# A change to a kernel

A Trainium2 kernel in raw Bass. Each change is traced through the code before it is run; then its result is given, and at the end why.

## The inputs

From the reference program:

~~~python
D_MODEL = 1024
BATCH = 1
SEQ = 256
DEPTH = 2
DEC_BATCH = 8
DEC_SEQ = 4
PAST_LEN = 2048
PAGE_SIZE = 128
SSD_HEAD_DIM = 64
SSD_INNER = D_MODEL
SSD_HEADS = SSD_INNER // SSD_HEAD_DIM
SSD_GROUPS = 2
SSD_HPG = SSD_HEADS // SSD_GROUPS
SSD_STATE = 128
SSD_CONV = 4
SSD_CHUNK = 128
SSD_CONV_DIM = SSD_INNER + 2 * SSD_GROUPS * SSD_STATE
SSD_IN = SSD_INNER + SSD_CONV_DIM + SSD_HEADS
RWKV_HEAD_DIM = 64
RWKV_DIM = D_MODEL
RWKV_HEADS = RWKV_DIM // RWKV_HEAD_DIM
RWKV_DECAY_LORA = 64
RWKV_A_LORA = 64
RWKV_GATE_LORA = 128
RWKV_IN = 3 * RWKV_DIM + RWKV_DECAY_LORA + RWKV_A_LORA + RWKV_GATE_LORA
RWKV_LN_EPS = 64e-5
MLA_HEADS = 8
MLA_NOPE = 128
MLA_ROPE = 64
MLA_QK = MLA_NOPE + MLA_ROPE
MLA_V = 128
MLA_Q_RANK = 512
MLA_KV_RANK = 256
MLA_IN = MLA_Q_RANK + MLA_KV_RANK + MLA_ROPE
MLA_OUT = MLA_HEADS * MLA_V
ROPE_BASE = 10000.0
Q_BLOCK = 128
IN_DIM = SSD_IN + RWKV_IN + MLA_IN
N_BRANCH = 3
D_FF = 2816
FFN_CONV = 3
NORM_EPS = 1e-6
~~~

The reference program's inputs, by name, type and shape:

~~~text
x_prompt: float32 [1, 256, 1024]
x_sample: float32 [8, 4, 1024]
cache_kv_latent: float32 [2, 160, 128, 256]
cache_k_rope: float32 [2, 160, 128, 64]
page_table: int32 [8, 16]
state_ssm: float32 [2, 8, 16, 64, 128]
state_ssm_conv: float32 [2, 8, 3, 1536]
state_rwkv: float32 [2, 8, 16, 64, 64]
state_rwkv_shift: float32 [2, 8, 3328]
state_ffn_conv: float32 [2, 8, 2, 5632]
norm_mix_g: float32 [2, 1024]
w_in: float32 [2, 1024, 6736]
ssd_conv_w: float32 [2, 4, 1536]
ssd_conv_b: float32 [2, 1536]
ssd_dt_bias: float32 [2, 16]
ssd_a_log: float32 [2, 16]
ssd_d: float32 [2, 16]
ssd_norm_g: float32 [2, 1024]
rwkv_shift_mu: float32 [2, 3328]
rwkv_w0: float32 [2, 1024]
rwkv_w_up: float32 [2, 64, 1024]
rwkv_a0: float32 [2, 1024]
rwkv_a_up: float32 [2, 64, 1024]
rwkv_g_up: float32 [2, 128, 1024]
rwkv_k_k: float32 [2, 1024]
rwkv_k_a: float32 [2, 1024]
rwkv_r_k: float32 [2, 16, 64]
rwkv_ln_g: float32 [2, 1024]
rwkv_ln_b: float32 [2, 1024]
mla_q_a_g: float32 [2, 512]
mla_w_q_b: float32 [2, 512, 8, 192]
mla_kv_a_g: float32 [2, 256]
mla_w_kb: float32 [2, 256, 8, 128]
mla_w_vb: float32 [2, 256, 8, 128]
mla_q_norm_g: float32 [2, 192]
mla_k_norm_g: float32 [2, 192]
w_gate: float32 [2, 1024, 3072]
b_gate: float32 [2, 3072]
w_o_ssd: float32 [2, 1024, 1024]
w_o_rwkv: float32 [2, 1024, 1024]
w_o_mla: float32 [2, 1024, 1024]
w_out: float32 [2, 1024, 1024]
norm_ffn_g: float32 [2, 1024]
ffn_w_up: float32 [2, 1024, 5632]
ffn_conv_w: float32 [2, 3, 5632]
ffn_conv_b: float32 [2, 5632]
ffn_w_down: float32 [2, 2816, 1024]
~~~

## The kernel

This version passes the check below. Parts that the changes do not touch are left out, as marked.

~~~python
from contextlib import ExitStack
import numpy as np
import concourse.bass as bass
from concourse import mybir
F32 = mybir.dt.float32
I32 = mybir.dt.int32
F32R = mybir.dt.float32r
ALU = mybir.AluOpType
ACT = mybir.ActivationFunctionType
AX = mybir.AxisListType
ds = bass.ds
P = 128
D = 1024
DT = D // P
SEQ = 256
DEPTH = 2
NB = 8
NS = 4
NSAM = NB * NS
T = SEQ + NSAM
# ... lines 21 to 23 left out
SSD_HEADS, SSD_GROUPS, SSD_STATE = 16, 2, 128
SSD_CONV_DIM = D + 2 * SSD_GROUPS * SSD_STATE
CT = SSD_CONV_DIM // P
SSD_IN = D + SSD_CONV_DIM + SSD_HEADS
RWKV_IN = 3 * D + 256
RT = RWKV_IN // P
HEADS, NOPE, ROPE, QRANK, KVRANK = 8, 128, 64, 512, 256
QK = NOPE + ROPE
D_FF = 2816
FT = D_FF // P
# ... lines 34 to 36 left out
OFF_RWKV = SSD_IN
OFF_MLA = SSD_IN + RWKV_IN
CH = 64
RING = 3
BANK = 512
PARAM_ROWS = [
    [("norm_mix_g", 8), ("rwkv_shift_mu", 26), ("rwkv_w0", 8), ("rwkv_a0", 8), ("rwkv_k_k", 8),
     ("rwkv_k_a", 8), ("rwkv_r_k", 8), ("rwkv_ln_g", 8), ("rwkv_ln_b", 8), ("b_gate", 24),
     ("norm_ffn_g", 8)],
    [("ssd_conv_w", 48), ("ssd_conv_b", 12), ("ssd_norm_g", 8), ("mla_q_a_g", 4),
     ("mla_kv_a_g", 2), ("ffn_conv_b", 44)],
# ... lines 48 to 50 left out
PCOL = {}
# ... lines 52 to 54 left out
        PCOL[_name] = (_t * P + _at, _n)
# ... lines 56 to 60 left out
CCOL = {}
# ... lines 62 to 69 left out
        at, n = CCOL[name]
# ... lines 71 to 91 left out
    inv = np.float32(10000.0) ** (-np.arange(32, dtype=np.float32) / np.float32(32))
    cos, sin = np.zeros((P, 96), np.float32), np.zeros((P, 96), np.float32)
    for n, (first, rows) in enumerate(TOK):
# ... lines 95 to 120 left out
    def __init__(self, eng, sem, base=0):
        self.eng, self.sem, self.base, self.n = eng, sem, base, 0
# ... lines 123 to 129 left out
    def col(self, name, j=0, n=None, rows=P):
        at, width = CCOL[name]
        return self.const[0:rows, at + j:at + (width if n is None else j + n)]
    def par(self, name, j=0, n=1):
        at, width = PCOL[name]
        return self.params[:, at + j:at + j + n]
# ... lines 136 to 139 left out
        sp = " ".join(names)
        first = f"(l {names[0]})" if names else "l"
        return s.rearrange(f"l {sp} -> {first} {' '.join(names[1:])}")
class Stage:
# ... lines 144 to 152 left out
    def sem(self, name):
        s = self.nc.alloc_semaphore(name + self.tag)
        self.sems.append(s)
        return s
    def sb(self, name, shape, dt=F32):
        return self.ctx.enter_context(self.nc.sbuf_tensor(name + self.tag, shape, dt))
    def ps(self, name, shape, dt=F32):
        return self.ctx.enter_context(self.nc.psum_tensor(name + self.tag, shape, dt))
    def block(self):
        return self.nc.Block(no_gpsimd_drain=True)
# ... lines 163 to 178 left out
def load_x(nc, k):
    with Stage(nc) as st:
        x_tm = st.sb("x_tm", [P, 3, D])
        banks = st.ps("x_banks", [P, 8, BANK])
        loaded, transposed, copied = st.sem("x_loaded"), st.sem("x_transposed"), st.sem("x_copied")
        with st.block() as block:
            @block.sync
            def _(sp):
                sp.dma_start(k.const[:, :], k.d["const"]).then_inc(loaded, 16)
                sp.dma_start(x_tm[:, 0:2, :], k.d["x_prompt"].rearrange("o (n p) d -> p (o n) d", p=P)).then_inc(loaded, 16)
                sp.dma_start(x_tm[0:NSAM, 2, :], k.d["x_sample"].rearrange("b t d -> (b t) d")).then_inc(loaded, 16)
            @block.tensor
            def _(pe):
                pe.wait_ge(loaded, 48)
                for d in range(DT):
                    for n, (first, rows) in enumerate(TOK):
                        last = nc.tensor.transpose(banks[:, d, first:first + rows],
                                                   x_tm[0:rows, n, d * P:(d + 1) * P], k.col("ident", 0, rows, rows))
                    last.then_inc(transposed, 1)
            @block.vector
            def _(dve):
# ... lines 200 to 305 stand in the diff
    at = (turn * RING + slot) * width + first_col
    sp.dma_start(ring[:, slot, :].rearrange("p (t n) -> p t n", n=width),
                 w[:, ds(at, width)].rearrange("(t p) n -> p t n", p=P)).then_inc(loaded[slot], 16)
def round_unit(nc, act, ring, heads, loaded, multiplied, rounded, turn, slot, first, per=16, tiles=DT * 2):
    act.wait_ge(loaded[slot], (turn + 1) * per)
    if not first:
        act.wait_ge(multiplied, (turn - 1) * RING + (slot + 1))
    nc.scalar.copy(heads[:, slot, 0:tiles * P], ring[:, slot, 0:tiles * P]).then_inc(rounded, 1)
def rest_unit(ops, eng, ring, heads, rests, rounded, split, turn, slot, tiles=DT * 2):
    eng.wait_ge(rounded, turn * RING + (slot + 1))
    ops.tensor_tensor(rests[:, slot, 0:tiles * P], ring[:, slot, 0:tiles * P],
                            heads[:, slot, 0:tiles * P].bitcast(F32), ALU.subtract).then_inc(split, 1)
def product(nc, out, wh, wl, xh, xl, start, stop):
    nc.tensor.matmul(out, wh, xh, start=start, stop=False)
    nc.tensor.matmul(out, wh, xl, start=False, stop=False)
    return nc.tensor.matmul(out, wl, xh, start=False, stop=stop)
def ahead(turn, slot):
# ... lines 323 to 423 stand in the diff
        wa_up = st.sb("wa_up", [P, D])
        g_up = st.sb("g_up", [P, D])
# ... lines 426 to 432 left out
        banks = st.ps("prep_banks", [P, 8, BANK])
# ... lines 434 to 442 left out
        summed, before, to_end = st.sem("decay_sums_ready"), st.sem("sum_before_ready"), st.sem("sum_to_end_ready")
# ... lines 444 to 447 left out
            def _(sp):
                sp.dma_start(wa_up[0:64, :], k.ldram("rwkv_w_up")).then_inc(up_in, 16)
                sp.dma_start(wa_up[64:128, :], k.ldram("rwkv_a_up")).then_inc(up_in, 16)
                sp.dma_start(g_up[:, :], k.ldram("rwkv_g_up")).then_inc(up_in, 16)
# ... lines 452 to 509 left out
                nc.gpsimd.tensor_tensor(rk[:, :, :], rk[:, :, :], bc(k.par("rwkv_r_k", 0, DT), T), ALU.mult).then_inc(bonus_in, 1)
# ... lines 511 to 566 left out
        Ln = st.sb("L_level", [P, 4, 4, P])
# ... lines 568 to 580 left out
        banks = st.ps("tile_banks", [P, 8, BANK])
        S = k.Sbd
        made, kept = st.sem("pair_products_made"), st.sem("pair_products_kept")
# ... lines 584 to 629 left out
                        last = nc.tensor.transpose(banks[:, q, i * P:(i + 1) * P], Ln[:, q, i, :], k.col("ident"))
# ... lines 631 to 698 left out
                        last = nc.tensor.transpose(banks[:, 6 + t // 4, t % 4 * P:(t % 4 + 1) * P], S[:, t, :], k.col("ident"))
# ... lines 700 to 755 left out
                    nc.vector.tensor_tensor(X[:, q, :, :], Ln[:, q, :, :], m("ident"), ALU.add).then_inc(x_kept, 1)
                    dve.wait_ge(z_made, q + 1)
                    nc.vector.tensor_tensor(Y[:, q, :, :], bank(q), m("ident"), ALU.add).then_inc(y_kept, 1)
# ... lines 759 to 788 left out
                def _(sp):
                    sp.wait_ge(st_kept, 2)
                    sp.dma_start(k.ldram("p_rwkv").rearrange("o (t h) v k -> (o h v) t k", h=2), state_rows[:, :, :]).then_inc(st_out, 16)
                    sp.wait_ge(st_out, 16)
def rwkv_norm(nc, k):
    with Stage(nc) as st:
        y, sq = st.sb("y_centred", [P, 2, D]), st.sb("y_squares", [P, 2, D])
        mean, var = st.sb("head_mean", [P, 2, 16]), st.sb("head_var", [P, 2, 16])
        banks = st.ps("y_banks", [P, 4, BANK])
        centred, squared, summed, inverse, normed, turned, step = (st.sem(n) for n in (
            "y_centred", "y_squared", "squares_summed", "inverse_root", "y_normed", "y_turned", "dve_step"))
# ... lines 800 to 838 left out
                        last = nc.tensor.transpose(banks[:, 2 * n + t // 4, t % 4 * P:(t % 4 + 1) * P], y[:, n, t * P:(t + 1) * P], k.col("ident"))
# ... lines 840 to 843 left out
        ring = st.sb("mla_w", [P, 4, DT, 256])
        heads, rests = st.sb("mla_w_heads", [P, 2, DT, 256], F32R), st.sb("mla_w_rests", [P, 2, DT, 256], F32R)
        sq = st.sb("mla_sq", [P, 6, T])
        inv = st.sb("mla_inv", [P, 2, T])
# ... lines 848 to 850 left out
        banks = st.ps("mla_banks", [P, 8, BANK])
        loaded = [st.sem(f"weights_loaded{i}") for i in range(4)]
        rounded, split, kv_in = st.sem("weights_rounded"), st.sem("weights_split"), st.sem("w_kb_w_vb_loaded")
        made, kept, squared = st.sem("products_made"), st.sem("products_kept"), st.sem("squared")
        summed, inverse, scaled = st.sem("summed"), st.sem("inverse_root"), st.sem("scaled")
        turned, lat_kept, step = st.sem("transposed"), st.sem("latent_rows_ready"), st.sem("dve_step")
        rotated, back, back_kept, stored = st.sem("rotated"), st.sem("kpe_turned_back"), st.sem("kpe_T_ready"), st.sem("stored")
# ... lines 858 to 892 left out
                        last = nc.tensor.matmul(banks[:, n, 0:T], k.col("ones"), sq[:, t, :], start=t == t0, stop=t == t1 - 1)
# ... lines 894 to 896 left out
                    last = nc.tensor.transpose(banks[0:rows, 2, n * ROPE:(n + 1) * ROPE], kpeT[:, first:first + rows], k.col("ident", 0, ROPE, ROPE))
# ... lines 898 to 906 left out
                    last = nc.tensor.transpose(banks[0:ROPE, 5, first:first + rows], k.kpe_tm[0:rows, n, :], k.col("ident", 0, rows, rows))
# ... lines 908 to 968 left out
        sq = st.sb("qk_sq", [P, 2, HEADS, QK])
        rot = st.sb("q_rope_products", [P, 4, HEADS, 32])
        gain = st.sb("qk_gain", [P, QK])
        ss = st.sb("qk_sumsq", [P, 2, HEADS])
        banks = st.ps("qkv_banks", [P, 8, BANK])
        loaded, made, step = st.sem("weights_loaded"), st.sem("rows_made"), st.sem("dve_step")
        q_kept, k_kept, v_kept = st.sem("q_kept"), st.sem("k_kept"), st.sem("v_kept")
        q_rope, squared, summed, inverse, normed = (st.sem(n) for n in ("q_rotated", "squared", "summed", "inverse_root", "normed"))
        turned, t_kept = st.sem("bank_turned"), st.sem("bank_kept")
# ... lines 978 to 983 left out
            def _(sp):
                sp.dma_start(w_q[:, :, :], k.ldram("mla_w_q_b").rearrange("(t p) h e -> p t (h e)", p=P)).then_inc(loaded, 16)
# ... lines 986 to 1110 left out
        rows = st.sb("sample_rows", [NSAM, 6, D])
        banks = st.ps("attn_banks", [P, 8, BANK])
        row_turned, row_kept, rows_out = st.sem("rows_turned"), st.sem("rows_kept"), st.sem("rows_stored")
# ... lines 1114 to 1116 left out
        normed, turned, t_kept, out, o_kept, step = (st.sem(n) for n in ("probs_normed", "probs_turned", "probs_T_ready", "head_made", "head_kept", "dve_step"))
# ... lines 1118 to 1120 left out
            def _(sp):
                sp.wait_ge(row_kept, 12)
                sp.dma_start(k.d["scratch_vec"].rearrange("t n d -> t n d"), rows[:, :, :]).then_inc(rows_out, 16)
                sp.wait_ge(rows_out, 16)
# ... lines 1125 to 1141 left out
                            last = nc.tensor.transpose(banks[0:NSAM, 6 + g % 2, i * P:(i + 1) * P], k.samT[:, g // 2, 4 * (g % 2) + i, :], k.col("ident"))
# ... lines 1143 to 1149 left out
                        last = nc.tensor.transpose(banks[:, 2 + b, j * P:(j + 1) * P], s[:, b, j * P:(j + 1) * P], k.col("ident"))
# ... lines 1151 to 1229 left out
        sq = st.sb("new_key_sq", [NSAM, HEADS * NOPE])
# ... lines 1231 to 1233 left out
        banks = st.ps("absorb_banks", [P, 8, BANK])
        turned, t_kept, made, qa_kept = st.sem("kb_turned"), st.sem("kb_T_kept"), st.sem("qa_made"), st.sem("qa_kept")
# ... lines 1236 to 1239 left out
            def _(sp):
                sp.dma_start(k.pages[:, :], k.d["page_table"].rearrange("b (o n) -> o (b n)", o=1)).then_inc(page_in, 16)
                sp.wait_ge(page_in, 16)
# ... lines 1243 to 1308 left out
def rwkv_sample_pool(nc, k, pool, step):
# ... lines 1310 to 1314 left out
    R, W, K, V, KK, KKA = range(6)
# ... lines 1316 to 1410 left out
            def _(pool):
                pool.wait_ge(rows_back, 16 * (6 * NB + 1))
                assert rwkv_sample_pool(nc, k, pool, pool_step) == POOL_STEPS
# ... lines 1414 to 1616 left out
            def _(act):
                act.wait_ge(v_ready, 1)
                nc.scalar.activation(stat2[:, :], stat2[:, :], ACT.Ln, bias=k.col("rwkv_eps"), scale=1.0 / 64).then_inc(inverse, 1)
                act.wait_ge(inverse, 1)
                nc.scalar.activation(stat2[:, :], stat2[:, :], ACT.Exp, scale=-0.5).then_inc(inverse, 1)
# ... lines 1622 to 1630 left out
            def _(pe):
                pe.wait_ge(back, 16)
                for t in range(DT):
                    last = nc.tensor.transpose(bank[:, t * NSAM:(t + 1) * NSAM], rows[:, t * P:(t + 1) * P], k.col("ident", 0, NSAM, NSAM))
                last.then_inc(turned, 1)
def ssd_project(nc, k):
    G, NZ, NU = 2, 4, 10
# ... lines 1638 to 1976 left out
            def _(sp):
                for b in range(NB):
                    sp.dma_start(k.ldram("s_ssm")[b:b + 1].rearrange("b (t h) p n -> (b h p) t n", h=2), k.ssm_nat[:, b, :, :]).then_inc(h_out, 16)
                sp.wait_ge(h_out, 16 * NB)
# ... lines 1981 to 1997 left out
            def _(dve):
                dve.wait_ge(inverse, 3)
                for d in range(DT):
                    nc.vector.scalar_tensor_tensor(k.yT[:, d, :], k.yT[:, d, :], k.par("ssd_norm_g", d), inv[:, d // 4, :], ALU.mult, ALU.mult)
def merge(nc, k):
    N = 3 * DT
    NU = N + DT // 2
    wg = k.ldram("w_gate")
    with Stage(nc) as st:
# ... lines 2007 to 2017 left out
        with st.block() as block:
# ... lines 2019 to 2078 left out
            def _(dve):
# ... lines 2080 to 2088 left out
                for u in range(N):
# ... lines 2090 to 2098 left out
                    ps = banks[:, 2 * (u % 4) + 1, 0:T]
# ... lines 2100 to 2112 left out
def ffn(nc, k):
    W = 2 + SEQ + NB * (2 + NS)
    HT, ND = FT // 2, 2 * DT
    wu = k.ldram("ffn_w_up")
    with Stage(nc) as st:
# ... lines 2118 to 2125 stand in the diff
        rows = st.sb("conv_last_rows", [2 + 2 * NB, 3, BANK])
        banks = st.ps("ffn_banks", [P, 8, BANK])
        loaded = [st.sem(f"weights_loaded{r}") for r in range(RING)]
        rounded, split, act_rounded, act_split = (st.sem(n) for n in ("weights_rounded", "weights_split", "product_rounded", "product_split"))
        made, freed, convolved, silu_done, unit_done = (st.sem(n) for n in ("unit_made", "unit_evacuated", "unit_convolved", "silu_ready", "unit_done"))
# ... lines 2131 to 2136 stand in the diff
        last2 = last_T[:, :, :].rearrange("p (g t) c -> p g t c", g=2)
        state2 = k.fconv_T[:, :, :].rearrange("p (g t) c -> p g t c", g=2)
        with st.block() as block:
            @block.sync
            def _(sp):
                def unit(i, r, first):
# ... lines 2143 to 2156 left out
            def _(pool):
                def unit(i, r, first):
                    rest_unit(nc.gpsimd, pool, ring, heads, rests, rounded, split, i, r)
                rounds(pool, FT, RING, unit)
                for u in range(FT, FT + ND):
# ... lines 2162 to 2167 stand in the diff
                        pe.wait_ge(freed, (i - 1) * RING + r + 1)
                    for g in range(2):
                        for t in range(DT):
# ... lines 2171 to 2196 left out
            def _(act):
                def silu(u, r):
                    act.wait_ge(convolved, u + 1)
                    nc.scalar.activation(gate[:, r, 0:W - 2], acc[:, r, 0, 0:W - 2], ACT.Silu).then_inc(silu_done, 1)
                def round_product(u, r):
                    act.wait_ge(unit_done, u + 1)
# ... lines 2203 to 2209 stand in the diff
                    if isinstance(i, int) and u + 2 >= FT:
                        heads_of(*ahead(i, r), tiles=HT)
                    else:
# ... lines 2213 to 2216 left out
                    src = banks[:, 2 * r:2 * r + 2, :]
# ... lines 2218 to 2229 left out
                for u in range(FT, FT + ND):
# ... lines 2231 to 2233 left out
                    if 0 <= q < 11:
# ... lines 2235 to 2240 left out
                        act.dma_start(k.ldram("p_ffn_conv").rearrange("o j c -> (o j) c")[:, c], rows[0:2, q % 3, :]).then_inc(stored[q % 3], 16)
                        act.dma_start(k.ldram("s_ffn_conv").rearrange("b j c -> (b j) c")[:, c], rows[2:2 + 2 * NB, q % 3, :]).then_inc(stored[q % 3], 16)
                for r in range(3):
                    act.wait_ge(stored[r], 32 * len(range(r, 11, 3)))
            @block.vector
# ... lines 2246 to 2251 stand in the diff
                    one = (slice(None), ds(u, 1), slice(None))
                    nc.vector.tensor_tensor(al[one].rearrange("p o t -> p (o t)"), prod[:, r, :],
                                            ah[one].bitcast(F32).rearrange("p o t -> p (o t)"), ALU.subtract).then_inc(act_split, 1)
# ... lines 2255 to 2259 left out
                def unit(i, r, first):
# ... lines 2261 to 2268 left out
                    for j in range(3):
                        for g in range(2):
                            at = PCOL["ffn_conv_w01"][0] + j * 2 * FT if j < 2 else PCOL["ffn_conv_w2"][0]
                            tap = k.params[:, ds(u + (at + g * FT), 1)]
                            bias = k.params[:, ds(u + (PCOL["ffn_conv_b"][0] + g * FT), 1)]
# ... lines 2274 to 2295 left out
def store_x(nc, k):
    with Stage(nc) as st:
        x_tm = st.sb("x_tm", [P, 3, D])
        banks = st.ps("x_banks", [P, 6, BANK])
        turned, kept, stored = st.sem("x_turned"), st.sem("x_rows_ready"), st.sem("x_stored")
        with st.block() as block:
            @block.tensor
            def _(pe):
                for n, (first, rows) in enumerate(TOK):
                    for d in range(DT):
                        last = nc.tensor.transpose(banks[0:rows, 2 * n + d // 4, d % 4 * P:(d % 4 + 1) * P], k.xT[:, d, first:first + rows], k.col("ident"))
                    last.then_inc(turned, 1)
            @block.vector
            def _(dve):
                for n, (first, rows) in enumerate(TOK):
                    dve.wait_ge(turned, n + 1)
                    nc.vector.tensor_copy(x_tm[0:rows, n, :], banks[0:rows, 2 * n:2 * n + 2, :].rearrange("p a n -> p (a n)")).then_inc(kept, 1)
            @block.sync
            def _(sp):
                sp.wait_ge(kept, 3)
# ... lines 2316 to 2337 stand in the diff
            rwkv_prepare(nc, k)
            k.Sbd = sb("state_T", [P, DT, P])
# ... lines 2340 to 2371 left out
        with ExitStack() as sd:
# ... lines 2373 to 2375 left out
            k.ssm_T, k.ssm_nat = sb("prompt_ssm_T", [P, D]), sb("ssm_native", [P, NB, DT, P])
            zero(nc, k.ssm_T)
            for tile in range(3):
# ... lines 2379 to 2385 stand in the diff
        with st.block() as block:
            @block.vector
            def _(dve):
                nc.vector.memset(buf[:, :], 0.0)
def hybrid_trunk(nc, dram):
    k = Kit(nc, dram)
    with ExitStack() as ctx:
        def sb(name, shape, dt=F32):
            return ctx.enter_context(nc.sbuf_tensor(name, shape, dt))
# ... lines 2395 to 2445 left out
~~~

## The check

Each version is built for the chip and then run in the instruction-level simulator with its race detector on. The run must end, and the outputs must be finite and agree with the reference within bounds. A version can fail by a data race, a semaphore race, a deadlock, NaN or inf, wrong values, a read of memory that it has not written, or a refusal by the build. The simulator fills memory that was never written with NaN and refuses most reads of bytes that still belong to an earlier tile.

## Change 1, to the kernel above

~~~diff
--- before.py
+++ after.py
@@ -200,106 +200,6 @@
                 for d in range(DT):
                     dve.wait_ge(transposed, d + 1)
                     nc.vector.tensor_copy(k.xT[:, d, :], banks[:, d, 0:T]).then_inc(copied, 1)
-def load_params(nc, k):
-    with Stage(nc) as st:
-        rows = st.sb("param_rows", [P, 4, P])
-        shift_rows = st.sb("shift_rows", [NB, RWKV_IN])
-        sconv_rows = st.sb("sconv_rows", [NB * 3, SSD_CONV_DIM])
-        fconv_rows = st.sb("fconv_rows", [NB * 2, 2 * D_FF])
-        banks = st.ps("param_banks", [P, 5, BANK])
-        params_in, states_in = st.sem("param_rows_loaded"), st.sem("state_rows_loaded")
-        small_in = st.sem("broadcast_rows_loaded")
-        transposed, copied = st.sem("param_bank_transposed"), st.sem("params_copied")
-        n_dma = sum(len(t) for t in PARAM_ROWS)
-        with st.block() as block:
-            @block.sync
-            def _(sp):
-                for t, group in enumerate(PARAM_ROWS):
-                    at = 0
-                    for name, n in group:
-                        if name == "ffn_conv_w01":
-                            src = k.ldram("ffn_conv_w")[0:2, :].rearrange("j (t p) -> (j t) p", p=P)
-                        elif name == "ffn_conv_w2":
-                            src = k.ldram("ffn_conv_w")[2:3, :].rearrange("j (t p) -> (j t) p", p=P)
-                        elif name == "ssd_conv_w":
-                            src = k.ldram(name).rearrange("j (t p) -> (j t) p", p=P)
-                        elif name == "rwkv_r_k":
-                            src = k.ldram(name).rearrange("(t h) d -> t (h d)", h=2)
-                        else:
-                            src = k.ldram(name).rearrange("(t p) -> t p", p=P)
-                        sp.dma_start(rows[at:at + n, t, :], src).then_inc(params_in, 16)
-                        at += n
-                sp.dma_start(shift_rows[:, :], k.ldram("state_rwkv_shift")).then_inc(states_in, 16)
-                sp.dma_start(sconv_rows[:, :], k.ldram("state_ssm_conv").rearrange("b j c -> (b j) c")).then_inc(states_in, 16)
-                sp.dma_start(fconv_rows[:, :], k.ldram("state_ffn_conv").rearrange("b j c -> (b j) c")).then_inc(states_in, 16)
-            @block.scalar
-            def _(act):
-                for buf, name in ((k.dt_bias, "ssd_dt_bias"), (k.a_log, "ssd_a_log"), (k.ssd_d, "ssd_d"),
-                                  (k.q_gain, "mla_q_norm_g"), (k.k_gain, "mla_k_norm_g")):
-                    act.dma_start(buf[:, :], k.d[name][ds(k.layer, 1), :].to_broadcast([P, buf.shape[1]])).then_inc(small_in, 16)
-                act.wait_ge(transposed, 1)
-                for t, group in enumerate(PARAM_ROWS):
-                    n = sum(x[1] for x in group)
-                    nc.scalar.copy(k.params[:, t * P:t * P + n], banks[:, 0, t * P:t * P + n]).then_inc(copied, 1)
-                act.wait_ge(transposed, 2)
-                nc.scalar.copy(k.shift_T[:, :, :], banks[:, 1, 0:RT * NB]).then_inc(copied, 1)
-                act.wait_ge(small_in, 80)
-            @block.tensor
-            def _(pe):
-                pe.wait_ge(params_in, 16 * n_dma)
-                for t, group in enumerate(PARAM_ROWS):
-                    n = sum(x[1] for x in group)
-                    last = nc.tensor.transpose(banks[:, 0, t * P:t * P + n], rows[0:n, t, :], k.col("ident", 0, n, n))
-                last.then_inc(transposed, 1)
-                pe.wait_ge(states_in, 48)
-                for bank, src, n, w, t0 in ((1, shift_rows, RT, NB, 0), (2, sconv_rows, CT, 3 * NB, 0),
-                                            (3, fconv_rows, FT, 2 * NB, 0), (4, fconv_rows, FT, 2 * NB, FT)):
-                    for t in range(n):
-                        last = nc.tensor.transpose(banks[:, bank, t * w:(t + 1) * w],
-                                                   src[:, (t0 + t) * P:(t0 + t + 1) * P], k.col("ident", 0, w, w))
-                    last.then_inc(transposed, 1)
-            @block.vector
-            def _(dve):
-                dve.wait_ge(transposed, 3)
-                nc.vector.tensor_copy(k.sconv_T[:, :, :], banks[:, 2, 0:CT * 24]).then_inc(copied, 1)
-                dve.wait_ge(transposed, 4)
-                nc.vector.tensor_copy(k.fconv_T[:, 0:FT, :], banks[:, 3, 0:FT * 16]).then_inc(copied, 1)
-                dve.wait_ge(transposed, 5)
-                nc.vector.tensor_copy(k.fconv_T[:, FT:2 * FT, :], banks[:, 4, 0:FT * 16]).then_inc(copied, 1)
-def rms_norm(nc, k, src, gain, heads, rests):
-    with Stage(nc) as st:
-        sq = st.sb("norm_sq", [P, DT, T])
-        inv = st.sb("norm_inv", [P, T])
-        total = st.ps("norm_total", [P, BANK])
-        squared, summed, inverse, scaled, rounded = (st.sem(n) for n in (
-            "squared", "squares_summed", "inverse_root_ready", "norm_scaled", "norm_rounded"))
-        with st.block() as block:
-            @block.scalar
-            def _(act):
-                for d in range(DT):
-                    nc.scalar.activation(sq[:, d, :], src[:, d, :], ACT.Square).then_inc(squared, 1)
-                act.wait_ge(summed, 1)
-                nc.scalar.activation(inv[:, :], total[:, 0:T], ACT.Ln, bias=k.col("eps"), scale=1.0 / D).then_inc(inverse, 1)
-                act.wait_ge(inverse, 1)
-                nc.scalar.activation(inv[:, :], inv[:, :], ACT.Exp, scale=-0.5).then_inc(inverse, 1)
-                for d in range(DT):
-                    act.wait_ge(scaled, d + 1)
-                    nc.scalar.copy(heads[:, d, :], sq[:, d, :]).then_inc(rounded, 1)
-            @block.tensor
-            def _(pe):
-                for d in range(DT):
-                    pe.wait_ge(squared, d + 1)
-                    last = nc.tensor.matmul(total[:, 0:T], k.col("ones"), sq[:, d, :], start=d == 0, stop=d == DT - 1)
-                last.then_inc(summed, 1)
-            @block.vector
-            def _(dve):
-                dve.wait_ge(inverse, 2)
-                for d in range(DT):
-                    nc.vector.scalar_tensor_tensor(sq[:, d, :], src[:, d, :], k.par(gain, d), inv[:, :],
-                                                   ALU.mult, ALU.mult).then_inc(scaled, 1)
-                for d in range(DT):
-                    dve.wait_ge(rounded, d + 1)
-                    nc.vector.tensor_tensor(rests[:, d, :], sq[:, d, :], heads[:, d, :].bitcast(F32), ALU.subtract)
 def load_unit(sp, k, ring, loaded, split, w, first_col, width, turn, slot, first):
     if not first:
         sp.wait_ge(split, (turn - 1) * RING + slot + 1)
@@ -323,101 +223,6 @@
     if slot + 2 < RING:
         return turn, slot + 2, isinstance(turn, int) and turn == 0
     return turn + 1, slot + 2 - RING, False
-def rwkv_project(nc, k):
-    G, N = 2, RT // 2
-    W = 1 + SEQ + NB * (NS + 1)
-    w = k.ldram("w_in")
-    with Stage(nc) as st:
-        ring = st.sb("w_ring", [P, RING, DT * G * P])
-        heads, rests = st.sb("w_heads", [P, RING, DT * G * P], F32R), st.sb("w_rests", [P, RING, DT * G * P], F32R)
-        raw = st.sb("u_padded", [P, RING, G, W])
-        diff = st.sb("shift_diff", [P, G, T])
-        last_T = st.sb("last_u", [P, RT, 1 + NB])
-        last_rows = st.sb("last_u_rows", [1 + NB, RWKV_IN])
-        banks = st.ps("u_banks", [P, 8, BANK])
-        loaded = [st.sem(f"weights_loaded{r}") for r in range(RING)]
-        multiplied, evacuated, mixed = st.sem("unit_multiplied"), st.sem("unit_evacuated"), st.sem("unit_mixed")
-        rounded, split = st.sem("weights_rounded"), st.sem("weights_split")
-        padded, diffed, kept = st.sem("pads_zero"), st.sem("diff_ready"), st.sem("last_tokens_kept")
-        turned, rows_out, stored = st.sem("last_transposed"), st.sem("last_rows_ready"), st.sem("last_stored")
-        sample = raw[:, :, :, 1 + SEQ:W].rearrange("p r g (b s) -> p r g b s", s=NS + 1)
-        with st.block() as block:
-            @block.sync
-            def _(sp):
-                rounds(sp, N, RING, lambda i, r, first: load_unit(
-                    sp, k, ring, loaded, split, w, OFF_RWKV, G * P, i, r, first))
-                sp.wait_ge(rows_out, 7)
-                sp.dma_start(k.ldram("p_rwkv_shift"), last_rows[0:1, :]).then_inc(stored, 16)
-                sp.dma_start(k.ldram("s_rwkv_shift"), last_rows[1:1 + NB, :]).then_inc(stored, 16)
-                sp.wait_ge(stored, 32)
-            @block.tensor
-            def _(pe):
-                def unit(i, r, first):
-                    pe.wait_ge(split, i * RING + (r + 1))
-                    if not first:
-                        pe.wait_ge(evacuated, (i - 1) * RING + r + 1)
-                    for g in range(G):
-                        for t in range(DT):
-                            c = slice((t * G + g) * P, (t * G + g + 1) * P)
-                            last = product(nc, banks[:, 2 * r + g, 0:T], heads[:, r, c], rests[:, r, c],
-                                           k.hh[:, t, :], k.hl[:, t, :], t == 0, t == DT - 1)
-                    last.then_inc(multiplied, 1)
-                rounds(pe, N, RING, unit)
-                pe.wait_ge(kept, 2 * N)
-                for t in range(RT):
-                    last = nc.tensor.transpose(banks[0:1 + NB, t // 4, t % 4 * P:(t % 4 + 1) * P], last_T[:, t, :], k.col("ident"))
-                    if t % 4 == 3 or t == RT - 1:
-                        last.then_inc(turned, 1)
-            @block.scalar
-            def _(act):
-                for r in range(2):
-                    round_unit(nc, act, ring, heads, loaded, multiplied, rounded, 0, r, True)
-                def unit(i, r, first):
-                    if not (isinstance(i, int) and i * RING + r + 2 >= N):
-                        round_unit(nc, act, ring, heads, loaded, multiplied, rounded, *ahead(i, r))
-                    act.wait_ge(multiplied, i * RING + r + 1)
-                    if not first:
-                        act.wait_ge(mixed, (i - 1) * RING + r + 1)
-                    nc.scalar.copy(raw[:, r, :, 1:1 + SEQ], banks[:, 2 * r:2 * r + 2, 0:SEQ])
-                    nc.scalar.copy(sample[:, r, :, :, 1:NS + 1],
-                                   banks[:, 2 * r:2 * r + 2, SEQ:T].rearrange("p g (b s) -> p g b s", s=NS)).then_inc(evacuated, 1)
-                rounds(act, N, RING, unit)
-                for q in range(7):
-                    act.wait_ge(turned, q + 1)
-                    n = min(4, RT - 4 * q) * P
-                    nc.scalar.copy(last_rows[:, q * 512:q * 512 + n], banks[0:1 + NB, q, 0:n]).then_inc(rows_out, 1)
-            @block.vector
-            def _(dve):
-                nc.vector.memset(raw[:, :, :, 0:1], 0.0).then_inc(padded, 1)
-                dve.wait_ge(padded, 1)
-                for r in range(2):
-                    rest_unit(nc.vector, dve, ring, heads, rests, rounded, split, 0, r)
-                def unit(i, r, first):
-                    u = i * RING + r
-                    if not (isinstance(i, int) and u + 2 >= N):
-                        rest_unit(nc.vector, dve, ring, heads, rests, rounded, split, *ahead(i, r)[0:2])
-                    dve.wait_ge(evacuated, u + 1)
-                    if not (first and r == 0):
-                        dve.wait_ge(mixed, u)
-                    nc.vector.tensor_copy(sample[:, r, :, :, 0], k.shift_T[:, ds(u * G, G), :]).then_inc(diffed, 1)
-                    nc.vector.tensor_tensor(diff[:, :, 0:SEQ], raw[:, r, :, 0:SEQ], raw[:, r, :, 1:SEQ + 1], ALU.subtract)
-                    nc.vector.tensor_copy(last_T[:, ds(u * G, G), 0:1], raw[:, r, :, SEQ:SEQ + 1]).then_inc(kept, 1)
-                    nc.vector.tensor_copy(last_T[:, ds(u * G, G), 1:1 + NB], sample[:, r, :, :, NS]).then_inc(kept, 1)
-                    dve.wait_ge(diffed, u * 2 + 1)
-                    nc.vector.tensor_tensor(diff[:, :, SEQ:T].rearrange("p g (b s) -> p g b s", s=NS),
-                                            sample[:, r, :, :, 0:NS], sample[:, r, :, :, 1:NS + 1],
-                                            ALU.subtract).then_inc(diffed, 1)
-                    dve.wait_ge(diffed, u * 2 + 2)
-                    for g in range(G):
-                        mu = k.params[:, ds(u * G + (PCOL["rwkv_shift_mu"][0] + g), 1)]
-                        nc.vector.scalar_tensor_tensor(k.fT[:, ds(u * G + g, 1), 0:SEQ].rearrange("p o t -> p (o t)"), diff[:, g, 0:SEQ], mu,
-                                                       raw[:, r, g, 1:SEQ + 1], ALU.mult, ALU.add)
-                        last = nc.vector.scalar_tensor_tensor(
-                            k.fT[:, ds(u * G + g, 1), SEQ:T].rearrange("p o (b s) -> p (o b) s", s=NS),
-                            diff[:, g, SEQ:T].rearrange("p (b s) -> p b s", s=NS), mu,
-                            sample[:, r, g, :, 1:NS + 1], ALU.mult, ALU.add)
-                    last.then_inc(mixed, 1)
-                rounds(dve, N, RING, unit)
 def rwkv_prepare(nc, k):
     r_f, k_f, v_f = k.fT[:, 0:8, :], k.fT[:, 8:16, :], k.fT[:, 16:24, :]
     with Stage(nc) as st:
@@ -2118,8 +1923,10 @@
         ring = st.sb("w_ring", [P, RING, 2 * DT * P])
         heads, rests = st.sb("w_heads", [P, RING, 2 * DT * P], F32R), st.sb("w_rests", [P, RING, 2 * DT * P], F32R)
         raw = st.sb("up_padded", [P, RING, 2, W])
-        acc = st.sb("conv_acc", [P, RING, 2, W])
-        gate = st.sb("up_silu", [P, RING, W])
+        work = st.sb("squares_then_conv", [P, RING * 3 * W])
+        sq = work[:, 0:DT * T].rearrange("p (d t) -> p d t", d=DT)
+        acc = work[:, 0:RING * 2 * W].rearrange("p (r g w) -> p r g w", r=RING, g=2)
+        gate = work[:, RING * 2 * W:RING * 3 * W].rearrange("p (r w) -> p r w", r=RING)
         prod = st.sb("ffn_product", [P, RING, T])
         ah, al = st.sb("ffn_act_heads", [P, FT, T], F32R), st.sb("ffn_act_rests", [P, FT, T], F32R)
         last_T = st.sb("conv_last", [P, 2 * FT, 2 + 2 * NB])
@@ -2131,6 +1938,9 @@
         step, kept, turned, rows_kept = (st.sem(n) for n in ("dve_step", "pads_zero", "rows_turned", "rows_kept"))
         stored = [st.sem(f"rows_stored{r}") for r in range(3)]
         added = st.sem("x_added")
+        squared, summed, inverse, scaled, headed, rested = (st.sem(n) for n in (
+            "squared", "squares_summed", "inverse_root_ready", "norm_scaled", "norm_headed", "norm_rested"))
+        total, inv = banks[:, 7, 0:T], prod[:, 0, :]
         sample = raw[:, :, :, 2 + SEQ:W].rearrange("p r g (b s) -> p r g b s", s=2 + NS)
         gate_s = gate[:, :, 2 + SEQ:W].rearrange("p r (b s) -> p r b s", s=2 + NS)
         acc_s = acc[:, :, :, 2 + SEQ:W].rearrange("p r g (b s) -> p r g b s", s=2 + NS)
@@ -2162,6 +1972,8 @@
                     rest_unit(nc.gpsimd, pool, ring, heads, rests, rounded, split, u // RING, u % RING, tiles=HT)
             @block.tensor
             def _(pe):
+                norm_sum(nc, k, pe, total, sq, squared, summed)
+                pe.wait_ge(rested, DT)
                 def unit(i, r, first):
                     pe.wait_ge(split, i * RING + (r + 1))
                     if not first:
@@ -2203,7 +2015,10 @@
                     nc.scalar.copy(ah[:, ds(u, 1), :].rearrange("p o t -> p (o t)"), prod[:, r, :]).then_inc(act_rounded, 1)
                 def heads_of(i, r, first, tiles=2 * DT):
                     round_unit(nc, act, ring, heads, loaded, made, rounded, i, r, first, per=32, tiles=tiles)
+                norm_squares(nc, k.xT, sq, squared)
+                norm_inverse(nc, k, act, total, inv, summed, inverse)
                 heads_of(0, 0, True)
+                norm_heads(nc, act, sq, k.hh, scaled, headed)
                 heads_of(0, 1, True)
                 def unit(i, r, first):
                     u = i * RING + r
@@ -2246,6 +2061,8 @@
             def _(dve):
                 nc.vector.memset(raw[:, :, :, 0:2], 0.0).then_inc(kept, 1)
                 dve.wait_ge(kept, 1)
+                norm_scale(nc, k, dve, k.xT, "norm_ffn_g", sq, inv, inverse, scaled)
+                norm_rests(nc, dve, sq, k.hh, k.hl, headed, rested)
                 PER = 3
                 def product_rest(u, r):
                     dve.wait_ge(act_rounded, u + 1)
@@ -2316,22 +2133,219 @@
                 sp.dma_start(k.d["y_prompt"].rearrange("o (n p) d -> p (o n) d", p=P), x_tm[:, 0:2, :]).then_inc(stored, 16)
                 sp.dma_start(k.d["y_sample"].rearrange("b t d -> (b t) d"), x_tm[0:NSAM, 2, :]).then_inc(stored, 16)
                 sp.wait_ge(stored, 32)
+def norm_squares(nc, src, sq, squared):
+    for d in range(DT):
+        nc.scalar.activation(sq[:, d, :], src[:, d, :], ACT.Square).then_inc(squared, 1)
+def norm_sum(nc, k, pe, total, sq, squared, summed):
+    for d in range(DT):
+        pe.wait_ge(squared, d + 1)
+        last = nc.tensor.matmul(total, k.col("ones"), sq[:, d, :], start=d == 0, stop=d == DT - 1, skip_group_check=True)
+    last.then_inc(summed, 1)
+def norm_inverse(nc, k, act, total, inv, summed, inverse):
+    act.wait_ge(summed, 1)
+    nc.scalar.activation(inv, total, ACT.Ln, bias=k.col("eps"), scale=1.0 / D).then_inc(inverse, 1)
+    act.wait_ge(inverse, 1)
+    nc.scalar.activation(inv, inv, ACT.Exp, scale=-0.5).then_inc(inverse, 1)
+def norm_scale(nc, k, dve, src, gain, sq, inv, inverse, scaled):
+    dve.wait_ge(inverse, 2)
+    for d in range(DT):
+        nc.vector.scalar_tensor_tensor(sq[:, d, :], src[:, d, :], k.par(gain, d), inv, ALU.mult, ALU.mult).then_inc(scaled, 1)
+def norm_heads(nc, act, sq, heads, scaled, headed):
+    for d in range(DT):
+        act.wait_ge(scaled, d + 1)
+        nc.scalar.copy(heads[:, d, :], sq[:, d, :]).then_inc(headed, 1)
+def norm_rests(nc, dve, sq, heads, rests, headed, rested):
+    for d in range(DT):
+        dve.wait_ge(headed, d + 1)
+        nc.vector.tensor_tensor(rests[:, d, :], sq[:, d, :], heads[:, d, :].bitcast(F32), ALU.subtract).then_inc(rested, 1)
+def rwkv_enter(nc, k):
+    G, N = 2, RT // 2
+    W = 1 + SEQ + NB * (NS + 1)
+    w = k.ldram("w_in")
+    with Stage(nc) as st:
+        ring = st.sb("w_ring", [P, RING, DT * G * P])
+        heads, rests = st.sb("w_heads", [P, RING, DT * G * P], F32R), st.sb("w_rests", [P, RING, DT * G * P], F32R)
+        raw = st.sb("u_padded", [P, RING, G, W])
+        diff = st.sb("shift_diff", [P, G, T])
+        last_T = st.sb("last_u", [P, RT, 1 + NB])
+        wide = st.sb("squares_then_last_rows", [P, RWKV_IN])
+        sq = wide[:, 0:DT * T].rearrange("p (d t) -> p d t", d=DT)
+        last_rows = wide[0:1 + NB, :]
+        inv = st.sb("norm_inv", [P, T])
+        rows = st.sb("param_rows", [P, 4, P])
+        shift_rows = st.sb("shift_rows", [NB, RWKV_IN])
+        sconv_rows = st.sb("sconv_rows", [NB * 3, SSD_CONV_DIM])
+        fconv_rows = k.fT[0:NB * 2, :, :].rearrange("p a b -> p (a b)")[:, 0:2 * D_FF]
+        banks = st.ps("u_banks", [P, 8, BANK])
+        loaded = [st.sem(f"weights_loaded{r}") for r in range(RING)]
+        multiplied, evacuated, mixed = st.sem("unit_multiplied"), st.sem("unit_evacuated"), st.sem("unit_mixed")
+        rounded, split = st.sem("weights_rounded"), st.sem("weights_split")
+        padded, diffed, kept = st.sem("pads_zero"), st.sem("diff_ready"), st.sem("last_tokens_kept")
+        turned, rows_out, stored = st.sem("last_transposed"), st.sem("last_rows_ready"), st.sem("last_stored")
+        total, turn_shift = banks[:, 6, 0:T], banks[:, 6, T:T + RT * NB]
+        mix_in, params_in, states_in, small_in = (st.sem(n) for n in (
+            "mix_rows_loaded", "param_rows_loaded", "state_rows_loaded", "broadcast_rows_loaded"))
+        p_turned, p_copied, s_turned, s_copied = (st.sem(n) for n in (
+            "param_rows_turned", "params_copied", "state_rows_turned", "states_copied"))
+        squared, summed, inverse, scaled, headed, rested = (st.sem(n) for n in (
+            "squared", "squares_summed", "inverse_root_ready", "norm_scaled", "norm_headed", "norm_rested"))
+        def load_rows(sp, t, sem):
+            at = 0
+            for name, n in PARAM_ROWS[t]:
+                if name == "ffn_conv_w01":
+                    src = k.ldram("ffn_conv_w")[0:2, :].rearrange("j (t p) -> (j t) p", p=P)
+                elif name == "ffn_conv_w2":
+                    src = k.ldram("ffn_conv_w")[2:3, :].rearrange("j (t p) -> (j t) p", p=P)
+                elif name == "ssd_conv_w":
+                    src = k.ldram(name).rearrange("j (t p) -> (j t) p", p=P)
+                elif name == "rwkv_r_k":
+                    src = k.ldram(name).rearrange("(t h) d -> t (h d)", h=2)
+                else:
+                    src = k.ldram(name).rearrange("(t p) -> t p", p=P)
+                sp.dma_start(rows[at:at + n, t, :], src).then_inc(sem, 16)
+                at += n
+        group_rows = [sum(x[1] for x in group) for group in PARAM_ROWS]
+        states = ((shift_rows, turn_shift, RT, NB, 0), (sconv_rows, banks[:, 4, 0:CT * 24], CT, 3 * NB, 0),
+                  (fconv_rows, banks[:, 5, 0:FT * 16], FT, 2 * NB, 0), (fconv_rows, banks[:, 3, 0:FT * 16], FT, 2 * NB, FT))
+        sample = raw[:, :, :, 1 + SEQ:W].rearrange("p r g (b s) -> p r g b s", s=NS + 1)
+        with st.block() as block:
+            @block.sync
+            def _(sp):
+                load_rows(sp, 0, mix_in)
+                sp.dma_start(shift_rows[:, :], k.ldram("state_rwkv_shift")).then_inc(states_in, 16)
+                def unit(i, r, first):
+                    load_unit(sp, k, ring, loaded, split, w, OFF_RWKV, G * P, i, r, first)
+                    if first and r == 1:
+                        sp.dma_start(sconv_rows[:, :], k.ldram("state_ssm_conv").rearrange("b j c -> (b j) c")).then_inc(states_in, 16)
+                        sp.dma_start(fconv_rows, k.ldram("state_ffn_conv").rearrange("b j c -> (b j) c")).then_inc(states_in, 16)
+                        for t in range(1, 4):
+                            load_rows(sp, t, params_in)
+                rounds(sp, N, RING, unit)
+                sp.wait_ge(rows_out, 7)
+                sp.dma_start(k.ldram("p_rwkv_shift"), last_rows[0:1, :]).then_inc(stored, 16)
+                sp.dma_start(k.ldram("s_rwkv_shift"), last_rows[1:1 + NB, :]).then_inc(stored, 16)
+                sp.wait_ge(stored, 32)
+            @block.tensor
+            def _(pe):
+                norm_sum(nc, k, pe, total, sq, squared, summed)
+                pe.wait_ge(mix_in, 16 * len(PARAM_ROWS[0]))
+                n = group_rows[0]
+                nc.tensor.transpose(banks[:, 7, 0:n], rows[0:n, 0, :], k.col("ident", 0, n, n)).then_inc(p_turned, 1)
+                pe.wait_ge(params_in, 16 * sum(len(group) for group in PARAM_ROWS[1:]))
+                for t in range(1, 4):
+                    n = group_rows[t]
+                    last = nc.tensor.transpose(banks[:, 7, t * P:t * P + n], rows[0:n, t, :], k.col("ident", 0, n, n))
+                last.then_inc(p_turned, 1)
+                pe.wait_ge(states_in, 48)
+                pe.wait_ge(inverse, 1)
+                for src, out, n, width, t0 in states:
+                    for t in range(n):
+                        last = nc.tensor.transpose(out[:, t * width:(t + 1) * width],
+                                                   src[:, (t0 + t) * P:(t0 + t + 1) * P], k.col("ident", 0, width, width))
+                    last.then_inc(s_turned, 1)
+                pe.wait_ge(rested, DT)
+                def unit(i, r, first):
+                    pe.wait_ge(split, i * RING + (r + 1))
+                    if first and r == 1:
+                        pe.wait_ge(s_copied, 4)
+                    if not first:
+                        pe.wait_ge(evacuated, (i - 1) * RING + r + 1)
+                    for g in range(G):
+                        for t in range(DT):
+                            c = slice((t * G + g) * P, (t * G + g + 1) * P)
+                            last = product(nc, banks[:, 2 * r + g, 0:T], heads[:, r, c], rests[:, r, c],
+                                           k.hh[:, t, :], k.hl[:, t, :], t == 0, t == DT - 1)
+                    last.then_inc(multiplied, 1)
+                rounds(pe, N, RING, unit)
+                pe.wait_ge(kept, 2 * N)
+                for t in range(RT):
+                    last = nc.tensor.transpose(banks[0:1 + NB, t // 4, t % 4 * P:(t % 4 + 1) * P], last_T[:, t, :], k.col("ident"))
+                    if t % 4 == 3 or t == RT - 1:
+                        last.then_inc(turned, 1)
+            @block.scalar
+            def _(act):
+                norm_squares(nc, k.xT, sq, squared)
+                norm_inverse(nc, k, act, total, inv[:, :], summed, inverse)
+                round_unit(nc, act, ring, heads, loaded, multiplied, rounded, 0, 0, True)
+                norm_heads(nc, act, sq, k.hh, scaled, headed)
+                round_unit(nc, act, ring, heads, loaded, multiplied, rounded, 0, 1, True)
+                for buf, name in ((k.dt_bias, "ssd_dt_bias"), (k.a_log, "ssd_a_log"), (k.ssd_d, "ssd_d"),
+                                  (k.q_gain, "mla_q_norm_g"), (k.k_gain, "mla_k_norm_g")):
+                    act.dma_start(buf[:, :], k.d[name][ds(k.layer, 1), :].to_broadcast([P, buf.shape[1]])).then_inc(small_in, 16)
+                def unit(i, r, first):
+                    if not (isinstance(i, int) and i * RING + r + 2 >= N):
+                        round_unit(nc, act, ring, heads, loaded, multiplied, rounded, *ahead(i, r))
+                    act.wait_ge(multiplied, i * RING + r + 1)
+                    if not first:
+                        act.wait_ge(mixed, (i - 1) * RING + r + 1)
+                    nc.scalar.copy(raw[:, r, :, 1:1 + SEQ], banks[:, 2 * r:2 * r + 2, 0:SEQ])
+                    nc.scalar.copy(sample[:, r, :, :, 1:NS + 1],
+                                   banks[:, 2 * r:2 * r + 2, SEQ:T].rearrange("p g (b s) -> p g b s", s=NS)).then_inc(evacuated, 1)
+                rounds(act, N, RING, unit)
+                act.wait_ge(small_in, 80)
+                for q in range(7):
+                    act.wait_ge(turned, q + 1)
+                    n = min(4, RT - 4 * q) * P
+                    nc.scalar.copy(last_rows[:, q * 512:q * 512 + n], banks[0:1 + NB, q, 0:n]).then_inc(rows_out, 1)
+            @block.vector
+            def _(dve):
+                nc.vector.memset(raw[:, :, :, 0:1], 0.0).then_inc(padded, 1)
+                dve.wait_ge(padded, 1)
+                dve.wait_ge(p_turned, 1)
+                nc.vector.tensor_copy(k.params[:, 0:group_rows[0]], banks[:, 7, 0:group_rows[0]]).then_inc(p_copied, 1)
+                dve.wait_ge(p_copied, 1)
+                norm_scale(nc, k, dve, k.xT, "norm_mix_g", sq, inv[:, :], inverse, scaled)
+                rest_unit(nc.vector, dve, ring, heads, rests, rounded, split, 0, 0)
+                norm_rests(nc, dve, sq, k.hh, k.hl, headed, rested)
+                dve.wait_ge(p_turned, 2)
+                for t in range(1, 4):
+                    nc.vector.tensor_copy(k.params[:, t * P:t * P + group_rows[t]], banks[:, 7, t * P:t * P + group_rows[t]])
+                for q, (dst, (src, out, n, width, t0)) in enumerate(zip((k.shift_T, k.sconv_T, k.fconv_T, k.fconv_T), states)):
+                    dve.wait_ge(s_turned, q + 1)
+                    nc.vector.tensor_copy(dst[:, t0:t0 + n, :], out.rearrange("p (t n) -> p t n", t=n)).then_inc(s_copied, 1)
+                dve.wait_ge(s_copied, 4)
+                rest_unit(nc.vector, dve, ring, heads, rests, rounded, split, 0, 1)
+                def unit(i, r, first):
+                    u = i * RING + r
+                    if not (isinstance(i, int) and u + 2 >= N):
+                        rest_unit(nc.vector, dve, ring, heads, rests, rounded, split, *ahead(i, r)[0:2])
+                    dve.wait_ge(evacuated, u + 1)
+                    if not (first and r == 0):
+                        dve.wait_ge(mixed, u)
+                    nc.vector.tensor_copy(sample[:, r, :, :, 0], k.shift_T[:, ds(u * G, G), :]).then_inc(diffed, 1)
+                    nc.vector.tensor_tensor(diff[:, :, 0:SEQ], raw[:, r, :, 0:SEQ], raw[:, r, :, 1:SEQ + 1], ALU.subtract)
+                    nc.vector.tensor_copy(last_T[:, ds(u * G, G), 0:1], raw[:, r, :, SEQ:SEQ + 1]).then_inc(kept, 1)
+                    nc.vector.tensor_copy(last_T[:, ds(u * G, G), 1:1 + NB], sample[:, r, :, :, NS]).then_inc(kept, 1)
+                    dve.wait_ge(diffed, u * 2 + 1)
+                    nc.vector.tensor_tensor(diff[:, :, SEQ:T].rearrange("p g (b s) -> p g b s", s=NS),
+                                            sample[:, r, :, :, 0:NS], sample[:, r, :, :, 1:NS + 1],
+                                            ALU.subtract).then_inc(diffed, 1)
+                    dve.wait_ge(diffed, u * 2 + 2)
+                    for g in range(G):
+                        mu = k.params[:, ds(u * G + (PCOL["rwkv_shift_mu"][0] + g), 1)]
+                        nc.vector.scalar_tensor_tensor(k.fT[:, ds(u * G + g, 1), 0:SEQ].rearrange("p o t -> p (o t)"), diff[:, g, 0:SEQ], mu,
+                                                       raw[:, r, g, 1:SEQ + 1], ALU.mult, ALU.add)
+                        last = nc.vector.scalar_tensor_tensor(
+                            k.fT[:, ds(u * G + g, 1), SEQ:T].rearrange("p o (b s) -> p (o b) s", s=NS),
+                            diff[:, g, SEQ:T].rearrange("p (b s) -> p b s", s=NS), mu,
+                            sample[:, r, g, :, 1:NS + 1], ALU.mult, ALU.add)
+                    last.then_inc(mixed, 1)
+                rounds(dve, N, RING, unit)
 def layer_program(nc, k):
-    def sb_in(scope):
-        return lambda name, shape: scope.enter_context(nc.sbuf_tensor(name, shape, F32))
-    load_params(nc, k)
-    rms_norm(nc, k, k.xT, "norm_mix_g", k.hh, k.hl)
+    def sb_in(scope, side="left"):
+        return lambda name, shape: scope.enter_context(nc.sbuf_tensor(name, shape, F32, side=side))
     with ExitStack() as lay:
-        sb = sb_in(lay)
+        rw = ExitStack()
+        k.fT = sb_in(rw)("fT", [P, RT, T])
+        rwkv_enter(nc, k)
+        sb = sb_in(lay, "right")
         k.o_rwkv = sb("o_rwkv", [P, DT, T])
         k.y_rows = k.o_rwkv[:, :, :].rearrange("p a b -> p (a b)")[:, 0:2 * D].rearrange("p (n d) -> p n d", n=2)
         k.sam_bonus, k.sam_gate = sb("sam_bonus", [P, DT, NSAM]), sb("sam_gate", [P, DT, NSAM])
         k.samT = sb("samT", [P, 6, DT, NSAM])
-        with ExitStack() as rw:
+        with rw:
             sb = sb_in(rw)
             k.gT, k.bonusT = sb("gT", [P, DT, SEQ]), sb("bonusT", [P, DT, SEQ])
-            k.fT = sb("fT", [P, RT, T])
-            rwkv_project(nc, k)
             k.alphaT, k.betaT = sb("alphaT", [P, DT, SEQ]), sb("betaT", [P, DT, SEQ])
             k.bendT, k.kendT = sb("bendT", [P, DT, SEQ]), sb("kendT", [P, DT, SEQ])
             k.chunk_decay = sb("chunk_decay", [P, DT, SEQ // CH])
@@ -2379,7 +2393,6 @@
                 ssd_tile(nc, k, tile)
             ssd_norm(nc, k)
         merge(nc, k)
-    rms_norm(nc, k, k.xT, "norm_ffn_g", k.hh, k.hl)
     ffn(nc, k)
 def zero(nc, buf):
     with Stage(nc) as st:
~~~

### Trace

1. Hunks, in order.
- `load_params` and `rms_norm` are removed, and with them their stages and semaphores.
- `rwkv_project` is removed.
- `ffn` gets `work` with views `sq`, `acc`, `gate`; six new semaphores; `total` in bank 7 and `inv` on `prod[:, 0, :]`.
- `ffn` PE, ACT and DVE streams get the norm helpers.
- New `norm_*` helpers.
- New `rwkv_enter`: weights ring, `wide` (sq, then last rows), `fconv_rows` inside `k.fT`, total and shift states in bank 6, params in bank 7, states in banks 4, 5, 3.
- `layer_program` allocates `fT` first on the left and the `lay` buffers on `side="right"`; both norm calls go.

2. Shapes in `ffn`. W = 2+256+48 = 306. `work` holds 3·3·306 = 2754 words. `sq` takes 0:2304, `acc` 0:1836, `gate` 1836:2754. The bytes equal the old acc plus gate (7344+3672 = 11016), so there is no growth.

3. Can `acc` or `gate` be written while `sq` is still needed? PE reads `sq` and raises `summed`; ACT's `act.wait_ge(summed, 1)` leads to `inverse`, on which DVE waits for 2. ACT reads `sq` again in `norm_heads` and raises `headed`, which `norm_rests` waits on for each d. The last `rests` raises `rested`; PE waits `pe.wait_ge(rested, DT)` before any unit, and the conv needs a unit made by PE. Closed by that wait. `inv` on `prod[:, 0, :]` is last read by `norm_scale`. Before the final `headed` can arrive, all eight `scaled` increments have fired, so a product made from unit 0 comes later.

4. Bank 7 in `ffn`: Ln reads `total` before `inverse` 1, and PE writes nothing more until `rested` reaches 8. Units evacuate from `banks[:, 2 * r:2 * r + 2, :]`, which are 0 to 5. Later uses of 6 and 7 are left out, but they follow `rested` on PE. Accumulation: `start=d == 0` clears the bits once, and no other matmul of the stream lands between. Closed.

5. Cycle in `ffn`? ACT: squares, wait `summed` (PE needs only squares), inverse, `heads_of(0,0)` (needs `loaded[0]`, no PE), then heads (needs `scaled` from DVE, which needs `inverse` 2). DVE's rests need `headed`. PE then runs. No cycle.

6. Space in `rwkv_enter`, per partition: fT 29952, three rings 73728, raw 7128 (W = 297), diff 2304, last_T 936, wide 13312, inv 1152, rows 2048, shift_rows 13312, sconv_rows 6144; sum 150016. The old peak in `rwkv_project`: lay buffers 9216+2048+6144, gT and bonusT 16384, fT 29952, rings 73728, raw, diff and last_T 10368, last_rows 13312; sum 161152. The new one is smaller over the same persistent set. At later points the same buffers are alive; only sides change.

7. `fconv_rows` is `k.fT[0:16]` flattened to 7488 words, cut at 5632: in bounds. Does a mix write overwrite it before PE has read it? The mix runs after DVE has passed `dve.wait_ge(s_turned, q + 1)` with q = 3, and `s_turned` 4 follows the last fconv transpose. PE waits `states_in` 48 = 3·16, all three DMAs, before reading. Closed.

8. `wide`: `last_rows` is written by ACT after `turned`, which PE raises after all units, which follow `rested`. The seven copies cover 6·512+256 = 3328 columns, so the stores read only written bytes. Closed.

9. Banks in `rwkv_enter`. Unit (i, r) writes 2r and 2r+1: 0/1, 2/3, 4/5. States use 6, 4, 5, 3. Unit (0,0) writes 0 and 1 only. Unit (0,1) waits `pe.wait_ge(s_copied, 4)`, so banks 3, 4, 5 are drained first. Bank 6: total 0:288, turn_shift 288:496, within 512. ACT's Ln read against the shift transposes is held by `pe.wait_ge(inverse, 1)`, since that increment completes the Ln. The end transposes reuse 0 to 6 after `kept` 26, when all copies are done.

10. Bank 7, the params. PE transposes group 0 (n = 8+26+8·7+24+8 = 122) into columns 0:122 and raises `p_turned` to 1. DVE, on `dve.wait_ge(p_turned, 1)`, runs `tensor_copy(k.params[:, 0:group_rows[0]], banks[:, 7, 0:group_rows[0]])` and raises `p_copied`. Does PE wait for `p_copied` before its next write to bank 7? PE's next lines are `pe.wait_ge(params_in, ...)` and then transposes to `banks[:, 7, t * P:t * P + n]` for t = 1..3. `params_in` is raised only by SP's DMAs. SP issues those after load units (0,0) and (0,1), which have no wait when first, and after the state loads. None depends on DVE. `p_copied` is waited on only by DVE itself.

11. So DVE's read of bank 7 and PE's writes to bank 7 have no edge between them. The columns are disjoint (0:122 against 128 up), but the partitions are the same 128. The Trainium skill's PSUM page says that a TensorE write and a VectorE access to one bank × quadrant at the same time collide, disjoint columns included, with wrong data for the reader, and that guarding must be by bank. In practice two weight loads delay `params_in`, so the overlap may not occur in time; yet nothing in the code orders the pair, and a detector that goes by order sees it on every schedule.

12. The second set of copies waits `p_turned` 2, after PE's last write to bank 7; PE never returns to bank 7. That half is clean.

13. Remaining order. DVE's mu comes from group 0, after `p_copied` 1. Shift states are read after `s_copied` 4. DVE stream: `p_turned` 1, `inverse` 2, `rounded` 1 (ACT after its inverse and `loaded[0]`), `headed`, `p_turned` 2, `s_turned` 4, `rounded` 2. PE stream: squares, `mix_in` 176, params, states, `rested`, `split` 1. ACT heads need `scaled`, issued before DVE's rest_unit. No cycle. `split` rises in order 1, 2, 3; the last unit u = 12 needs 13, and the look-ahead covers it.

14. Operands: params and state copies moved to DVE read one PSUM input each and write SBUF, which is legal; GpSimd gets nothing in PSUM. `side=` and `skip_group_check` belong to the builder, and the printed lines do not settle them.

15. Weighed: the aliases, counts and space hold. The one fault found is bank 7 in `rwkv_enter`: PE's transposes of groups 1 to 3 against DVE's copy of group 0, with no wait between. Disjoint bytes and the likely gap in time leave room for a pass if only true overlaps are counted. The forecast is a PSUM bank conflict reported as a race.

Verdict before the run: it fails with a data race (chance of passing: 36 in 100).

### Result

The version failed with a data race.

~~~text
PsumBankConflict: PSUM bank conflict (core 0): PE WRITE(u_banks_2) and the earlier DVE READ(u_banks_2) both use PSUM bank 7, partitions 0-31, and nothing orders them: the earlier instruction is DVE instruction #10 and engine PE is only synchronized with DVE instructions through #8.
Prior Instruction I-1140 : DVE TensorCopy wait:S[param_rows_turned_2]>=1 out=[dt.float32@params_set:[[512, 128], [1, 122]]] in=[dt.float32@u_banks_2_set+3584:[[4096, 128], [1, 122]]]  update:S[params_copied_2]++1
Current Instruction I-342 :  PE Matmult wait:S[param_rows_loaded_2]>=128 out=[dt.float32@u_banks_2_set+3712:[[4096, 128], [1, 118]]] in=[dt.float32@const_set:[[2346, 118], [1, 118]], dt.float32@param_rows_2_set+128:[[512, 118], [1, 128]]] start_tensor_calc=True stop_tensor_calc=True is_transpose=True tile_size=(128, 128) tile_position=(0, 0) 
~~~

## Trying a fix

Steps 10 and 11 found this. PE I-342 writes group 1's 118 columns at offset 3712 of `u_banks_2`; DVE #10, I-1140, reads 122 columns from 3584, both bank 7. PE is synchronized only through DVE #8; it needs a wait on `p_copied`.

~~~diff
--- before.py
+++ after.py
@@ -2232,4 +2232,5 @@
                 n = group_rows[0]
                 nc.tensor.transpose(banks[:, 7, 0:n], rows[0:n, 0, :], k.col("ident", 0, n, n)).then_inc(p_turned, 1)
+                pe.wait_ge(p_copied, 1)
                 pe.wait_ge(params_in, 16 * sum(len(group) for group in PARAM_ROWS[1:]))
                 for t in range(1, 4):
~~~

The copy's own increment now precedes every further write to bank 7. DVE reaches that copy needing only its pad memset and `p_turned` 1, which PE has already raised, so no cycle forms. `p_copied` rises once, so the count is exact, and no space changes. Banks 3 to 6 were rechecked and are held by `inverse` and `s_copied`. A hidden fault in left-out parts or in the builder's `side=` placement remains the risk. Chance of passing: 88 in 100.

The patched version passed the check.

The run confirms that PE's wait on `p_copied` settles the reported pair and that no further fault is reported; the patched version was not run on a chip. The patch cures the fault and adds only the order that the bank needs. It gives up the overlap of DVE's copy of group 0 with PE's transposes of groups 1 to 3.

## Why change 1 failed

The deciding rule is in the message and on the Trainium skill's PSUM page: guard by bank × quadrant, not by address. Disjoint columns therefore do not excuse the pair.

In the passing kernel `load_params` raised `transposed` once, after all four groups, and PE's next write went to bank 1.

A chip would be harmed where the two accesses overlap in time: the skill page gives error 1004 and mostly wrong data for the reader. Whether they overlap on silicon is not run.

The trace in hindsight. The forecast was right. Steps 10 and 11 decided it, and they hold. The doubt in step 15, that a pass remained possible if "only true overlaps are counted", is settled: the message objects because "nothing orders them". The builder question left open in step 14 is settled too, since the failing version reached the simulator and the patched version passed. Step 11's delay of `params_in` by "two weight loads" is a guess at timing. Step 14 is wrong in a detail that does not touch the verdict: only the params copies and the `shift_T` copy moved to DVE, while `load_params` already copied `sconv_T` and `fconv_T` there. Step 13's look-ahead leans on `rounds`, and step 4's later use of banks 6 and 7 on lines, none of which are printed.

To carry over. When one batch of TensorE writes to a PSUM bank is split in two so that another engine can read the first part early, check that the read is ordered before TensorE's next write to the same bank and quadrant, even at disjoint columns.
